# A change to a kernel

A Trainium2 kernel in Tile for eight cores. Each change is traced through the code before it is run; then its result is given, and at the end why.

## The inputs

From the reference program:

~~~python
D_MODEL = 2048
BATCH = 1
SEQ = 256
DEPTH = 2
N_MIXERS = 2
N_HEADS = 16
HEAD_DIM = D_MODEL // N_HEADS
Q_BLOCK = 128
CONV_WIDTH = 3
D_FF = 4 * D_MODEL
N_MOD = 6
RMS_EPS = 1e-6
FORGET_BIAS_CENTER = 3.0
kernel_name = 'fox_shortconv_hybrid_adaln'
_drawn_inputs = setup_float32
def setup_float32(seed: int = 0) -> dict:
    key = jax.random.key(0)
    ks = jax.random.split(key, 16)
    D = D_MODEL
    n_fox = (DEPTH + 1) // 2
    n_conv = DEPTH // 2
    nrm = lambda k, shape, fan_in, mult=1.0: jax.random.normal(k, shape, jnp.float32) * (mult * fan_in ** -0.5)
    return {
        'x': jax.random.normal(ks[0], (BATCH, SEQ, D), jnp.float32),
        'c': jax.random.normal(ks[1], (BATCH, D), jnp.float32),
        'ada_w': nrm(ks[2], (DEPTH, D, N_MOD * D), D, 0.5),
        'ada_b': 0.01 * jax.random.normal(ks[3], (DEPTH, N_MOD * D), jnp.float32),
        'norm_mix': 1.0 + 0.02 * jax.random.normal(ks[4], (DEPTH, D), jnp.float32),
        'norm_mlp': 1.0 + 0.02 * jax.random.normal(ks[5], (DEPTH, D), jnp.float32),
        'fox_w_in': nrm(ks[6], (n_fox, D, 3 * D + N_HEADS), D),
        'fox_b_f': FORGET_BIAS_CENTER + 0.1 * jax.random.normal(ks[7], (n_fox, N_HEADS), jnp.float32),
        'fox_w_out': nrm(ks[8], (n_fox, D, D), D),
        'conv_w_in': nrm(ks[9], (n_conv, D, 3 * D), D),
        'conv_w': nrm(ks[10], (n_conv, CONV_WIDTH, D), CONV_WIDTH),
        'conv_w_out': nrm(ks[11], (n_conv, D, D), D),
        'mlp_w_up': nrm(ks[12], (DEPTH, D, D_FF), D),
        'mlp_w_down': nrm(ks[13], (DEPTH, D_FF, D), D_FF),
        'final_norm': 1.0 + 0.02 * jax.random.normal(ks[14], (D,), jnp.float32),
    }
def setup_float32(seed=0):
    import zlib
    import numpy as np
    out = dict(_drawn_inputs(seed))
    spreads = {}
    factors = {'norm_mix': 4.547, 'norm_mlp': 4.27, 'fox_b_f': 64.0, 'final_norm': 7.657}
    for name, (base, spread) in spreads.items():
        noise = np.random.default_rng([zlib.crc32(name.encode()), seed]).standard_normal(out[name].shape)
        drawn = base * np.exp(spread * noise) if base else spread * noise
        out[name] = __import__('jax').numpy.asarray(drawn.astype(out[name].dtype))
    for name, factor in factors.items():
        out[name] = (out[name] * factor).astype(out[name].dtype)
    return out
def setup_inputs():
    return {k: jnp.asarray(v).astype(jnp.bfloat16) for k, v in setup_float32(0).items()}
~~~

## The kernel

This version passes the check below. Parts that the changes do not touch are left out, as marked.

~~~python
from concourse import mybir
import concourse.bass as bass
from concourse.masks import make_identity
from concourse.libnrt import PhysicalAddress, logical_to_physical_core_id, get_dma_mask_from_physical
BF = mybir.dt.bfloat16
HF = mybir.dt.float16
F32 = mybir.dt.float32
ALU = mybir.AluOpType
ACT = mybir.ActivationFunctionType
AX = mybir.AxisListType
GROUPS = [list(range(8))]
D = 2048
TH = 128
NH = 2
EPS = 1e-6
NEG = -1e30
RING = 16
DEPTH_Q = 4
FU = False
F0B = False
F1B = False
F2B = False
FY = False
def input_shard_spec():
    eight = ("core_a", "core_b", "hbm")
    return {
        "norm_mix": (None, eight),
        "norm_mlp": (None, eight),
        "final_norm": (eight,),
        "conv_w": (None, None, eight),
        "fox_w_out": (None, None, eight),
        "conv_w_out": (None, None, eight),
        "mlp_w_up": (None, None, eight),
        "mlp_w_down": (None, eight, None),
    }
class K:
    pass
def fused_send(tc, cc, sem, src_of, dst_of):
    same = src_of(0) is src_of(1)
    for arm in tc.SwitchCoreId([mybir.EngineType.Pool], n=256):
        me = arm.logical % 8
        base = arm.logical - me
        phys = [logical_to_physical_core_id(base + r, arm.node_id_4, trn_type="TRN2") for r in range(8)]
        mask = min(get_dma_mask_from_physical(arm.pa.phys, p) for p in phys)
        pas = [PhysicalAddress.from_phys(p) for p in phys]
        dst = [bass.Dst(dst_of(me), rid=pas[r].rid, pnc=pas[r].pnc, write_sem=sem.sem) for r in range(8)]
        if same:
            tr = [bass.RemoteDMATransfer(dma_engine_mask=mask, srcs=[src_of(0)], dsts=dst)]
        else:
            tr = [bass.RemoteDMATransfer(dma_engine_mask=mask, srcs=[src_of(r)], dsts=[dst[r]]) for r in range(8)]
        cc.remote_dma_fused(tr)
    return 64
def kernel(tc, ins, outs):
    nc = tc.nc
    out = outs[0]
    nc.scalar.preload_act_table_set("natural_log_exp_and_others")
    from contextlib import ExitStack
    with ExitStack() as es:
        cst = es.enter_context(tc.sbuf_pool(name="cst", bufs=1))
        ring = es.enter_context(tc.sbuf_pool(name="ring", bufs=RING))
        wk = es.enter_context(tc.sbuf_pool(name="wk", bufs=2))
        gp = es.enter_context(tc.sbuf_pool(name="gp", bufs=2))
        pmm = es.enter_context(tc.psum_pool(name="pmm", bufs=4))
        psm = es.enter_context(tc.psum_pool(name="psm", bufs=2))
        pat = es.enter_context(tc.psum_pool(name="pat", bufs=2))
        es.enter_context(tc.manual_schedule(engines={mybir.EngineType.PE, mybir.EngineType.DVE, mybir.EngineType.Activation}))
        def cols(ap2d, off, n):
            return ap2d[:, off:off + n].rearrange("(k p) f -> p k f", p=128)
        def dyn(ap2d, base, n=256):
            return ap2d[:, bass.ds(pid * n + base, n)].rearrange("(k p) f -> p k f", p=128)
        def ada_src(l, c):
            return dyn(ins["ada_w"][l], c * D)
        def up_src(l, j):
            return cols(ins["mlp_w_up"][l], 256 * j, 256)
        def down_src(l, j):
            return ins["mlp_w_down"][l][:, 512 * j:512 * j + 512].rearrange("(k p) f -> p k f", p=128)
        fw = ins["fox_w_in"][0]
        cw = ins["conv_w_in"][0]
        def make_plan(pid):
            A = lambda l, c: (("ada", l, c), ada_src(l, c))
            U = lambda l, j: (("up", l, j), up_src(l, j))
            Dn = lambda l, j: (("down", l, j), down_src(l, j))
            C = lambda i: (("conv", i), dyn(cw, i * D))
            F = lambda i: (("fox", i), dyn(fw, i * D))
            plan = [A(0, 0), A(0, 1), F(0), F(1), F(2), A(0, 2), A(0, 3), (("fox_out",), cols(ins["fox_w_out"][0], 0, 256)), A(0, 4)]
            plan += [U(0, j) for j in range(4)] + [A(0, 5)] + [Dn(0, j) for j in range(4)]
            plan += [A(1, 0), A(1, 1), C(1), C(2), C(0), (("conv_out",), cols(ins["conv_w_out"][0], 0, 256)), A(1, 2), A(1, 3), A(1, 4)]
            plan += [U(1, j) for j in range(4)] + [A(1, 5)] + [Dn(1, j) for j in range(4)]
            return plan
        PRE = ["xt", "xn", "xnT", "hT"]
# ... lines 91 to 101 left out
        def load_next():
            key, src = plan[state.next]
            kt, n = src.shape[1], src.shape[2]
            t = ring.tile([128, kt, n], BF, name="w", tag="w")
# ... lines 106 to 108 left out
            W[key] = t
# ... lines 110 to 114 left out
        def finish(key):
            used.add(key)
            order = PRE + [k for k, _ in plan]
            while state.done < len(order) and order[state.done] in used:
                state.done += 1
            pump()
        vec = cst.tile([48, 128], BF, name="vec")
        nc.vector.memset(vec[:], 0.0)
        ident_f = cst.tile([128, 128], F32, name="ident_f")
        make_identity(nc, ident_f[:])
        ident = cst.tile([128, 128], BF, name="ident")
        nc.vector.tensor_copy(ident[:], ident_f[:])
        ident_h = cst.tile([128, 128], HF, name="ident_h")
        nc.vector.tensor_copy(ident_h[:], ident_f[:])
        gpid = nc.gpsimd.partition_id()
        cvec = cst.tile([16, 128], BF, name="cvec")
        xt = ring.tile([128, NH, D], BF, name="xt", tag="w")
        xn_t = ring.tile([128, NH, D], HF, name="xn", tag="w")
        xnT = ring.tile([128, 16, 256], HF, name="xnT", tag="w")
        hT = ring.tile([128, 16, 256], HF, name="hT", tag="w")
# ... lines 135 to 146 left out
        for l in range(2):
            nc.gpsimd.dma_start(
                out=vec[12 * l:12 + 12 * l, :],
                in_=ins["ada_b"][l].rearrange("(c f) -> c f", f=D)[:, bass.ds(gpid * 256, 256)].rearrange("c (b p) -> c b p", p=128))
        NMIX, NMLP, NFIN, CONVW = 24, 28, 32, 34
        bft = cst.tile([128, 2], BF, name="bft")
        nc.gpsimd.dma_start(out=bft[:], in_=ins["fox_b_f"][:, bass.ds(gpid * 2, 2)].to_broadcast([128, 2]))
        load_next()
        load_next()
        wf = cst.tile([128, 16, 2], BF, name="wf")
        with nc.allow_non_contiguous_dma(reason="two forget columns"):
            nc.sync.dma_start(out=wf[:], in_=dyn(fw, 3 * D, 2))
        load_next()
        xown = cst.tile([128, NH, 256], BF, name="xown")
        nc.sync.dma_start(out=xown[:], in_=xin[:, bass.ds(pid * 256, 256)].rearrange("(h t) f -> t h f", t=128))
        pump()
        ones_f = cst.tile([128, 128], F32, name="ones_f")
        nc.vector.memset(ones_f[:], 1.0)
        ones_b = cst.tile([128, 1], BF, name="ones_b")
        nc.vector.memset(ones_b[:], 1.0)
        eps_t = cst.tile([128, 1], F32, name="eps_t")
        nc.vector.memset(eps_t[:], EPS)
        u0 = cst.tile([128, 256], BF, name="u0")
# ... lines 170 to 172 left out
        u1 = cst.tile([128, 256], BF, name="u1")
# ... lines 174 to 176 left out
        mask_f = cst.tile([128, 128], F32, name="mask_f")
# ... lines 178 to 180 left out
        mask = cst.tile([128, 128], BF, name="mask")
        nc.gpsimd.tensor_copy(mask[:], mask_f[:])
        cu = cst.tile([128, 2, 256 + 2], F32, name="cu")
        nc.gpsimd.memset(cu[:, :, 0:2], 0.0)
        cact = cst.tile([128, 16, 2], BF, name="cact")
        def activate_c():
            pc = psm.tile([128, 16], BF, name="pc", tag="ps")
            nc.tensor.transpose(pc[:], cvec[:], ident[0:16, 0:16])
            cT = cst.tile([128, 16], F32, name="cT")
            nc.vector.tensor_copy(cT[:], pc[:])
            csg = cst.tile([128, 16], F32, name="csg")
            nc.scalar.activation(csg[:], cT[:], ACT.Exp, scale=-1.0)
            nc.vector.tensor_scalar(csg[:], csg[:], 1.0, None, op0=ALU.add)
            nc.vector.reciprocal(csg[:], csg[:])
            nc.vector.tensor_mul(csg[:], csg[:], cT[:])
            nc.vector.tensor_copy(cact[:, :, 0], csg[:])
            nc.vector.tensor_sub(cact[:, :, 1], csg[:], cact[:, :, 0])
        vT = cst.tile([128, 48], F32, name="vT")
        def vectors():
            pv = psm.tile([128, 48], BF, name="pv", tag="ps")
            nc.tensor.transpose(pv[:], vec[:], ident[0:48, 0:48])
            nc.vector.tensor_copy(vT[:], pv[:])
        mods = {}
        def ada(l, c):
            w = W[("ada", l, c)]
            ps = psm.tile([128, 2, 2], F32, name="pada", tag="ps")
            for b in range(2):
                for k in range(16):
                    nc.tensor.matmul(ps[:, b, :], w[:, k, b * 128:(b + 1) * 128], cact[:, k, :],
                                     start=(k == 0), stop=(k == 15))
            m = cst.tile([128, 2], F32, name="mod%d%d" % (l, c))
            nc.vector.tensor_add(m[:], ps[:, :, 0], vT[:, 12 * l + 2 * c:12 * l + 2 * c + 2])
            nc.vector.tensor_add(m[:], ps[:, :, 1], m[:])
            mods[l, c] = m
            finish(("ada", l, c))
        def gain_scale(l, c, row, name):
            a = cst.tile([128, 2], F32, name=name)
            nc.vector.scalar_tensor_tensor(a[:], mods[l, c][:], 1.0, vT[:, row:row + 2], op0=ALU.add, op1=ALU.mult)
            return a
        def exchange(dst, src, pattern, kind, h, fused=False):
            with tc.collective(replica_groups=GROUPS, shared_outs=[dst], sems=1, stream="h%d" % h) as cc:
                (r,) = cc.sems
                if fused and kind == "repeat":
                    if kind == "repeat":
                        inc = fused_send(tc, cc, r, lambda q: src, lambda me: dst[:, me])
                    else:
                        inc = fused_send(tc, cc, r, lambda q: src[:, q, :], lambda me: dst[:, me, :])
                else:
                    inc = cc.remote_dma_broadcast_einops(dst, src, remote_sem=r, **{kind: pattern})
                cc.wait_inc(r, inc, acquire=[dst])
        xinv = {}
        def xstats(h, part=None):
            if part == 1:
                nc.vector.tensor_scalar(xn_t[:, h, :], xt[:, h, :], xinv[h][:], None, op0=ALU.mult)
                return
            ssq = wk.tile([128, 1], F32, name="ssq")
            junk = gp.tile([128, D], BF, name="junk", tag="dsend")
            nc.scalar.activation(junk[:], xt[:, h, :], ACT.Square, accum_out=ssq[:])
            lnv = wk.tile([128, 1], F32, name="lnv")
            nc.scalar.activation(lnv[:], ssq[:], ACT.Ln, bias=eps_t[:], scale=1.0 / D)
            inv = wk.tile([128, 1], F32, name="inv")
            nc.scalar.activation(inv[:], lnv[:], ACT.Exp, scale=-0.5)
            xinv[h] = inv
            if part is None:
                xstats(h, 1)
        def xtrans(h):
            for g in range(2):
                pt = pmm.tile([128, 8, 128], HF, name="pt", tag="mm")
                for k in range(8):
                    nc.tensor.transpose(pt[:, k, :], xn_t[:, h, (8 * g + k) * 128:(8 * g + k + 1) * 128], ident_h[:])
                eng = nc.vector.tensor_copy if g == 0 else nc.scalar.copy
                eng(xnT[:, 8 * g:8 * g + 8, h * TH:(h + 1) * TH], pt[:])
        def hmod(h):
            ts = slice(h * TH, (h + 1) * TH)
            for k in range(16):
                r, b = divmod(k, 2)
                sc, sh0 = ag0[:, r, b:b + 1], ag0[:, r, 2 + b:3 + b]
                if k % 4 == 3:
                    nc.gpsimd.tensor_scalar(hT[:, k, ts], xnT[:, k, ts], sc, sh0, op0=ALU.mult, op1=ALU.add)
                elif k % 2 == 0:
                    nc.vector.tensor_scalar(hT[:, k, ts], xnT[:, k, ts], sc, sh0, op0=ALU.mult, op1=ALU.add)
                else:
                    nc.scalar.activation(hT[:, k, ts], xnT[:, k, ts], ACT.Identity, scale=sc, bias=sh0)
        xres = [None, None]
        def residual():
            pr = pmm.tile([128, 2, 256], BF, name="pr", tag="mm")
            for h in range(NH):
                for b in range(2):
                    nc.tensor.transpose(pr[:, b, h * TH:(h + 1) * TH], xown[:, h, b * 128:(b + 1) * 128], ident[:])
# ... lines 270 to 286 stand in the diff
                nc.vector.tensor_copy(kT[:, :, ts], ps[:])
            if h == 1:
                finish(("fox", i))
        def proj_v(h):
            ts = slice(h * TH, (h + 1) * TH)
            w = W[("fox", 2)]
            ps = pmm.tile([128, 256], F32, name="pvv", tag="mm")
            for k in range(16):
                nc.tensor.matmul(ps[:], hT[:, k, ts], w[:, k, :], start=(k == 0), stop=(k == 15))
            nc.scalar.copy(vv[:, h, :], ps[:])
            if h == 1:
                finish("hT")
                finish(("fox", 2))
        def forget(h):
            ts = slice(h * TH, (h + 1) * TH)
            ps = psm.tile([128, 2], F32, name="pfg", tag="ps")
            for k in range(16):
                nc.tensor.matmul(ps[:], hT[:, k, ts], wf[:, k, :], start=(k == 0), stop=(k == 15))
            z = wk.tile([128, 2], F32, name="z")
            nc.vector.tensor_add(z[:], ps[:], bft[:])
            az = wk.tile([128, 2], F32, name="az")
            nc.scalar.activation(az[:], z[:], ACT.Abs)
            nc.scalar.activation(az[:], az[:], ACT.Exp, scale=-1.0)
            nc.scalar.activation(az[:], az[:], ACT.Ln, bias=1.0)
            lf = wk.tile([128, 2], F32, name="lf")
            nc.vector.scalar_tensor_tensor(lf[:], z[:], 0.0, az[:], op0=ALU.min, op1=ALU.subtract)
            lw = lf[:].rearrange("p (b o) -> p b o", o=1).to_broadcast([128, 2, 128])
            nc.vector.tensor_copy(lfb[:, h, 0], lw)
            nc.vector.tensor_sub(lfb[:, h, 1], lw, lfb[:, h, 0])
        pn_ = {}
        def scores(h):
            nk = (h + 1) * TH
            ts = slice(h * TH, (h + 1) * TH)
            ps = pat.tile([128, 2, 256], F32, name="psc", tag="pa")
            for hd in range(2):
                s = ps[:, hd, 0:nk]
                for e in range(2):
                    nc.tensor.matmul(s, lfb[:, 0, e, hd, :], u0[:, 0:nk], start=(e == 0), stop=False)
                    if h == 1:
                        nc.tensor.matmul(s, lfb[:, 1, e, hd, :], u1[:, 0:nk], start=False, stop=False)
                nc.tensor.matmul(ps[:, hd, ts], ident[:], mask[:], start=False, stop=False)
                nc.tensor.matmul(s, qT[:, hd, ts], kT[:, hd, 0:nk], start=False, stop=True)
            mx = wk.tile([128, 2], F32, name="mx")
            nc.vector.reduce_max(mx[:], ps[:, :, 0:nk], axis=AX.X)
            nc.vector.tensor_scalar(mx[:], mx[:], -1.0, None, op0=ALU.mult)
            pexp = wk.tile([128, 2, 256], HF, name="pexp")
            sm = wk.tile([128, 2], F32, name="sm")
            for hd in range(2):
                nc.scalar.activation(pexp[:, hd, 0:nk], ps[:, hd, 0:nk], ACT.Exp, bias=mx[:, hd:hd + 1],
                                     accum_out=sm[:, hd:hd + 1])
            nc.vector.reciprocal(sm[:], sm[:])
            pn = wk.tile([128, 2, 256], HF, name="pn")
            for hd in range(2):
                nc.vector.tensor_scalar(pn[:, hd, 0:nk], pexp[:, hd, 0:nk], sm[:, hd:hd + 1], None, op0=ALU.mult)
            pn_[h] = pn
        pTs_ = {}
        def ptrans(h):
            pn = pn_[h]
            pT = pat.tile([128, 2, 2, 128], HF, name="pTp", tag="pa")
            pTs = wk.tile([128, 2, 2, 128], HF, name="pTs")
            for hd in range(2):
                for kb in range(h + 1):
                    nc.tensor.transpose(pT[:, hd, kb, :], pn[:, hd, kb * TH:(kb + 1) * TH], ident_h[:])
            nc.vector.tensor_copy(pTs[:, :, 0:h + 1, :], pT[:, :, 0:h + 1, :])
            pTs_[h] = pTs
        def pv_send(h, fused):
            pTs = pTs_[h]
            po = pat.tile([128, 2, TH], F32, name="po", tag="pa")
            for hd in range(2):
                for kb in range(h + 1):
                    nc.tensor.matmul(po[:, hd, :], vv[:, kb, hd * 128:(hd + 1) * 128], pTs[:, hd, kb, :],
                                     start=(kb == 0), stop=(kb == h))
            o = gp.tile([128, 2, TH], HF, name="osend", tag="osend")
            nc.vector.tensor_copy(o[:], po[:])
# ... lines 361 to 394 stand in the diff
            nc.vector.tensor_scalar(dg[:], ident_f[:], inv[:], None, op0=ALU.mult)
            return dg
        def inv_bcast(dg):
            ps = psm.tile([128, 128], F32, name="pib", tag="ps")
            nc.tensor.matmul(ps[:], ones_f[:], dg[:], start=True, stop=True)
            ib = wk.tile([128, 128], F32, name="ib")
            nc.scalar.copy(ib[:], ps[:])
            return ib
        def mixer_out(key, src, gate, h, l):
            w = W[key]
            ps = pmm.tile([128, 2, TH], F32, name="pwo", tag="mm")
            xn = cst.tile([128, 2, TH], F32, name="xmid%d_%d" % (l, h), tag="xmid%d" % h)
            for b in range(2):
                for k in range(16):
                    nc.tensor.matmul(ps[:, b, :], w[:, k, b * 128:(b + 1) * 128], src[:, k // 2, k % 2, :], start=(k == 0), stop=(k == 15))
            for b in range(2):
                nc.vector.scalar_tensor_tensor(xn[:, b, :], ps[:, b, :], gate[:, b:b + 1], xres[h][:, b, :],
                                               op0=ALU.mult, op1=ALU.add)
# ... lines 413 to 452 stand in the diff
            return rg
        def reduce(l, h, rg, gate):
            ps = pmm.tile([128, 2, TH], F32, name="prd", tag="mm")
            for r in range(8):
                nc.tensor.matmul(ps[:].rearrange("p b t -> p (b t)"), ident[:], rg[:, r, :], start=(r == 0), stop=(r == 7))
            xn = cst.tile([128, 2, TH], F32, name="xend%d_%d" % (l, h), tag="xend%d" % h)
            for b in range(2):
# ... lines 460 to 476 stand in the diff
            exchange(yg[:], y[:], "R p b t -> S p R b t", "repeat", h, fused)
            return yg
        grow = cst.tile([128, 256], F32, name="grow")
        frow = cst.tile([128, 256], F32, name="frow")
        def row_of(dst, v):
            ps = pmm.tile([128, 2, 128], F32, name="prow", tag="mm")
            for b in range(2):
                dg = wk.tile([128, 128], F32, name="dgr", tag="dg")
# ... lines 485 to 531 stand in the diff
        vectors()
        ada(0, 0)
        ada(0, 1)
        a0 = gain_scale(0, 1, NMIX, "a0")
        am = cst.tile([128, 4], F32, name="am")
        nc.vector.tensor_copy(am[:, 0:2], a0[:])
        nc.vector.tensor_copy(am[:, 2:4], mods[0, 0][:])
        ag0 = cst.tile([128, 8, 4], F32, name="ag0")
        exchange(ag0[:], am[:], "R p f -> S p R f", "repeat", 0)
        xstats(1, 0)
# ... lines 542 to 554 stand in the diff
        proj_qk(1, 1)
        residual()
        scores(1)
        proj_v(0)
        ptrans(0)
        ada(0, 2)
        og0 = pv_send(0, FU)
        proj_v(1)
        ptrans(1)
# ... lines 564 to 577 stand in the diff
                self.us = [wk.tile([128, 8, TH], BF, name="u", tag="u") for _ in range(2)]
                self.ds = [gp.tile([128, 16, TH], BF, name="dsend", tag="dsend") for _ in range(2)]
                self.ib = [None, None]
            def up(self, h, j, g, last):
                if j == 0:
                    dg = diag_inv(g)
                ps = proj_mm(("up", self.l, j), g, last)
                if j == 0:
                    self.ib[h] = inv_bcast(dg)
                up_evac(ps, self.ib[h], self.us[h], j)
            def down(self, h, j, last):
                down(self.l, h, j, self.us[h], self.ds[h], last)
            def send(self, h):
                return dsend(self.ds[h], h, False)
        M = MLP(0)
        for j in range(4):
            M.up(0, j, g0, False)
            M.up(1, j, g1, True)
        ada(0, 5)
        for j in range(4):
            M.down(0, j, False)
        rg0 = M.send(0)
# ... lines 600 to 670 stand in the diff
~~~

## The check

Each version is built for the chip and then run in the instruction-level simulator with its race detector on. The run must end, and the outputs must be finite and agree with the reference within bounds. A version can fail by a data race, a semaphore race, a deadlock, NaN or inf, wrong values, a read of memory that it has not written, or a refusal by the build. The simulator fills memory that was never written with NaN and refuses most reads of bytes that still belong to an earlier tile. Tile gives a tile its slot at its first write; tiles of one tag take their slots in the order in which the code first writes them, while other ready work may be reordered; a deadlock over slots is found when the kernel is built. The race detector takes semaphore waits and drains, with what follows from them, as order. Queue order serves between TensorE's matmuls and transposes, except in the row-tile case below; on another engine it does not order a compute instruction's write after an earlier compute instruction's read, whatever the distance. It also counts as data races, when nothing orders them, two engines on one PSUM bank and 32-partition quadrant, reads included; two matmuls from different row tiles of one tiling mode into one bank and quadrant; and two Pool instructions in which different Q7 cores both read or both write the same 16 partitions, the cores being counted from each operand's start partition. A wait on an engine's compute instruction covers its earlier compute instructions. Most reads of SBUF or PSUM bytes last written under another tensor's name are refused, padding included.

## Change 1, to the kernel above

~~~diff
--- before.py
+++ after.py
@@ -270,17 +270,19 @@
             for h in range(NH):
                 xres[h] = cst.tile([128, 2, TH], F32, name="xres0_%d" % h)
                 nc.vector.tensor_copy(xres[h][:], pr[:, :, h * TH:(h + 1) * TH])
-        qT = cst.tile([128, 2, 256], HF, name="qT")
-        kT = cst.tile([128, 2, 256], HF, name="kT")
-        vv = cst.tile([128, NH, 256], HF, name="vv")
+        qT = cst.tile([128, 2, 256], HF, name="qT", tag="qT")
+        kT = cst.tile([128, 2, 256], HF, name="kT", tag="kT")
+        vv = cst.tile([128, NH, 256], HF, name="vv", tag="vv")
         lfb = cst.tile([128, NH, 2, 2, 128], BF, name="lfb")
-        def proj_qk(i, h):
+        def proj_qk(i, h, between=None):
             ts = slice(h * TH, (h + 1) * TH)
             w = W[("fox", i)]
             ps = pmm.tile([128, 2, TH], F32, name="pqk", tag="mm")
             for b in range(2):
                 for k in range(16):
                     nc.tensor.matmul(ps[:, b, :], w[:, k, b * 128:(b + 1) * 128], hT[:, k, ts], start=(k == 0), stop=(k == 15))
+                if b == 0 and between is not None:
+                    between()
             if i == 0:
                 nc.scalar.mul(qT[:, :, ts], ps[:], float(128 ** -0.5))
             else:
@@ -361,34 +363,37 @@
             og = gp.tile([128, 8, 2, TH], HF, name="og%d" % h, tag="ex", bufs=4)
             exchange(og[:], o[:], "R p b t -> S p R b t", "repeat", h, fused)
             return og
-        def sumsq(xn):
-            sq = wk.tile([128, 2, TH], BF, name="sq")
-            nc.scalar.activation(sq[:], xn[:], ACT.Square)
+        sq_, ss_ = {}, {}
+        def square(h):
+            sq = wk.tile([128, 2, TH], BF, name="sq", tag="sq")
+            nc.scalar.activation(sq[:], xres[h][:], ACT.Square)
+            sq_[h] = sq
+        def sumsq(h):
             ps = psm.tile([128, 1], F32, name="pss", tag="ps")
             for b in range(2):
-                nc.tensor.matmul(ps[:], sq[:, b, :], ones_b[:], start=(b == 0), stop=(b == 1))
-            m = gp.tile([128, 2, TH + 2], BF, name="msg")
-            nc.vector.tensor_copy(m[:, 0, TH + 1:TH + 2], ps[:])
-            nc.vector.tensor_sub(m[:, 1, TH + 1:TH + 2], ps[:], m[:, 0, TH + 1:TH + 2])
-            return m
-        def msend(m, xn, h, a, sh, fused):
-            for b in range(2):
-                nc.vector.tensor_scalar(m[:, b, 0:TH], xn[:, b, :], a[:, b:b + 1], None, op0=ALU.mult)
-            if sh is None:
-                nc.vector.memset(m[:, :, TH:TH + 1], 0.0)
-            else:
-                nc.vector.tensor_copy(m[:, :, TH:TH + 1], sh[:].rearrange("p (b o) -> p b o", o=1))
-            g = gp.tile([128, 16, TH + 2], BF, name="g%d" % h, tag="g")
+                nc.tensor.matmul(ps[:], sq_[h][:, b, :], ones_b[:], start=(b == 0), stop=(b == 1))
+            ss_[h] = ps
+        def msend(h, a, sh, fused=False):
+            m = gp.tile([128, 2, TH + 4], BF, name="msg", tag="msg")
+            for b in range(2):
+                nc.vector.tensor_scalar(m[:, b, 0:TH], xres[h][:, b, :], a[:, b:b + 1], None, op0=ALU.mult)
+            nc.vector.tensor_copy(m[:, :, TH:TH + 1], sh[:].rearrange("p (b o) -> p b o", o=1))
+            nc.vector.tensor_copy(m[:, 0, TH + 2:TH + 4].bitcast(F32), ss_[h][:])
+            g = gp.tile([128, 16, TH + 4], BF, name="g%d" % h, tag="g")
             exchange(g[:].rearrange("p (r b) t -> p r b t", b=2), m[:], "R p b t -> S p R b t", "repeat", h, fused)
             return g
+        def inv_of(ssum):
+            lnv = wk.tile([128, 1], F32, name="lnv2")
+            n = ssum.shape[0]
+            nc.scalar.activation(lnv[0:n], ssum, ACT.Ln, bias=eps_t[0:n], scale=1.0 / D)
+            inv = wk.tile([128, 1], F32, name="inv2")
+            nc.scalar.activation(inv[0:n], lnv[0:n], ACT.Exp, scale=-0.5)
+            return inv
         def token_inv(g):
             ss = wk.tile([128, 1], F32, name="ss")
-            nc.vector.reduce_sum(ss[:], g[:, :, TH + 1:TH + 2].rearrange("p k o -> p (k o)"), axis=AX.X)
-            lnv = wk.tile([128, 1], F32, name="lnv2")
-            nc.scalar.activation(lnv[:], ss[:], ACT.Ln, bias=eps_t[:], scale=1.0 / D)
-            inv = wk.tile([128, 1], F32, name="inv2")
-            nc.scalar.activation(inv[:], lnv[:], ACT.Exp, scale=-0.5)
-            return inv
+            part = g[:].rearrange("p (r b) t -> p r b t", b=2)[:, :, 0, TH + 2:TH + 4].bitcast(F32)
+            nc.vector.reduce_sum(ss[:], part, axis=AX.XY)
+            return inv_of(ss[:])
         def diag_inv(g):
             inv = token_inv(g)
             dg = wk.tile([128, 128], F32, name="dg")
@@ -413,40 +418,39 @@
             xres[h] = xn
             if h == 1:
                 finish(key)
-        def proj_mm(key, g, last):
+        def proj_mm(key, g, last, between=None):
             w = W[key]
             ps = pmm.tile([128, 2, TH + 1], F32, name="pup", tag="mm")
             for b in range(2):
                 for k in range(16):
                     nc.tensor.matmul(ps[:, b, :], w[:, k, b * 128:(b + 1) * 128], g[:, k, 0:TH + 1],
                                      start=(k == 0), stop=(k == 15))
+                if b == 0 and between is not None:
+                    between()
             if last:
                 finish(key)
             return ps
+        def times_inv(ps, ib, name):
+            t = wk.tile([128, 2, TH], F32, name=name)
+            nc.vector.tensor_mul(t[:], ps[:, :, 0:TH], ib[:].rearrange("p (o t) -> p o t", o=1).to_broadcast([128, 2, TH]))
+            return t
         def up_evac(ps, ib, u, j):
-            for b in range(2):
-                t = wk.tile([128, TH], F32, name="t1")
-                nc.vector.tensor_mul(t[:], ps[:, b, 0:TH], ib[:])
-                t2 = wk.tile([128, TH], F32, name="t2")
-                nc.vector.tensor_scalar(t2[:], t[:], ps[:, b, TH:TH + 1], 0.0, op0=ALU.add, op1=ALU.max)
-                nc.scalar.activation(u[:, 2 * j + b, :], t2[:], ACT.Square)
-        def conv_evac(ps, ib, i):
-            z = wk.tile([128, 2, TH], F32, name="cz%d" % i)
-            for b in range(2):
-                nc.vector.tensor_mul(z[:, b, :], ps[:, b, 0:TH], ib[:])
-                nc.vector.tensor_scalar(z[:, b, :], z[:, b, :], ps[:, b, TH:TH + 1], None, op0=ALU.add)
-            return z
-        def down(l, h, j, u, s, last):
+            t = times_inv(ps, ib, "t1")
+            t2 = wk.tile([128, 2, TH], F32, name="t2")
+            for b in range(2):
+                nc.vector.tensor_scalar(t2[:, b, :], t[:, b, :], ps[:, b, TH:TH + 1], 0.0, op0=ALU.add, op1=ALU.max)
+            nc.scalar.activation(u[:, 2 * j:2 * j + 2, :], t2[:], ACT.Square)
+        def down(l, h, j, u, s, last, t0=0, tn=TH):
             w = W[("down", l, j)]
-            ps = pmm.tile([128, 4, TH], F32, name="pdn", tag="mm")
-            for b in range(4):
-                for k in range(8):
-                    nc.tensor.matmul(ps[:, b, :], w[:, k, b * 128:(b + 1) * 128], u[:, k, :],
-                                     start=(k == 0), stop=(k == 7))
+            for q in range(2):
+                ps = pmm.tile([128, 2, TH], F32, name="pdn", tag="mm")
+                for b in range(2):
+                    for k in range(8):
+                        nc.tensor.matmul(ps[:, b, 0:tn], w[:, k, (2 * q + b) * 128:(2 * q + b + 1) * 128], u[:, k, t0:t0 + tn],
+                                         start=(k == 0), stop=(k == 7))
+                (nc.scalar.copy, nc.vector.tensor_copy)[q](s[:, 4 * j + 2 * q:4 * j + 2 * q + 2, 0:tn], ps[:, :, 0:tn])
             if last:
                 finish(("down", l, j))
-            nc.scalar.copy(s[:, 4 * j:4 * j + 2, :], ps[:, 0:2, :])
-            nc.vector.tensor_copy(s[:, 4 * j + 2:4 * j + 4, :], ps[:, 2:4, :])
         def dsend(s, h, fused):
             rg = gp.tile([128, 8, 256], BF, name="rg%d" % h, tag="ex", bufs=4)
             exchange(rg[:], s[:].rearrange("p (r b) t -> p r (b t)", b=2), "R p S f -> S p R f", "rearrange", h, fused)
@@ -460,17 +464,34 @@
                 nc.vector.scalar_tensor_tensor(xn[:, b, :], ps[:, b, :], gate[:, b:b + 1], xres[h][:, b, :],
                                                op0=ALU.mult, op1=ALU.add)
             xres[h] = xn
-        def conv_gate(h, pz):
+        cst_ = {}
+        def conv_c(h, ps, ib):
+            t = times_inv(ps, ib, "t1")
+            z = wk.tile([128, 2, TH], F32, name="czc")
+            for b in range(2):
+                nc.vector.tensor_scalar(z[:, b, :], t[:, b, :], ps[:, b, TH:TH + 1], None, op0=ALU.add)
+            cst_["z"] = z
+        def conv_u(h, ps, ib):
+            t = times_inv(ps, ib, "t1")
+            z = cst_["z"]
+            o0 = h * TH
+            acc = wk.tile([128, 2, TH], F32, name="acc")
+            for b in range(2):
+                nc.vector.scalar_tensor_tensor(cu[:, b, 2 + o0:2 + o0 + TH], t[:, b, :], ps[:, b, TH:TH + 1], z[:, b, :],
+                                               op0=ALU.add, op1=ALU.mult)
+            for b in range(2):
+                nc.vector.tensor_scalar(acc[:, b, :], cu[:, b, o0:o0 + TH], vT[:, CONVW + b:CONVW + 1 + b], None, op0=ALU.mult)
+                for t_ in (1, 2):
+                    nc.vector.scalar_tensor_tensor(acc[:, b, :], cu[:, b, o0 + t_:o0 + t_ + TH],
+                                                   vT[:, CONVW + 2 * t_ + b:CONVW + 2 * t_ + b + 1],
+                                                   acc[:, b, :], op0=ALU.mult, op1=ALU.add)
+            cst_["acc"] = acc
+        def conv_b(h, ps, ib):
+            t = times_inv(ps, ib, "t1")
             y = gp.tile([128, 2, TH], BF, name="ysend", tag="osend")
-            nc.gpsimd.tensor_mul(cu[:, :, 2 + h * TH:2 + (h + 1) * TH], pz[1][:], pz[2][:])
-            for b in range(2):
-                acc = wk.tile([128, TH], F32, name="acc")
-                o0 = h * TH
-                nc.vector.tensor_scalar(acc[:], cu[:, b, o0:o0 + TH], vT[:, CONVW + b:CONVW + 1 + b], None, op0=ALU.mult)
-                for t in (1, 2):
-                    nc.vector.scalar_tensor_tensor(acc[:], cu[:, b, o0 + t:o0 + t + TH], vT[:, CONVW + 2 * t + b:CONVW + 2 * t + b + 1],
-                                                   acc[:], op0=ALU.mult, op1=ALU.add)
-                nc.vector.tensor_mul(y[:, b, :], acc[:], pz[0][:, b, :])
+            for b in range(2):
+                nc.vector.scalar_tensor_tensor(y[:, b, :], t[:, b, :], ps[:, b, TH:TH + 1], cst_["acc"][:, b, :],
+                                               op0=ALU.add, op1=ALU.mult)
             return y
         def ysend(h, y, fused):
             yg = gp.tile([128, 8, 2, TH], BF, name="yg%d" % h, tag="ex", bufs=4)
@@ -485,47 +506,43 @@
                 nc.vector.tensor_scalar(dg[:], ident_f[:], v[:, b:b + 1], None, op0=ALU.mult)
                 nc.tensor.matmul(ps[:, b, :], ones_f[:], dg[:], start=True, stop=True)
             nc.vector.tensor_copy(dst[:], ps[:].rearrange("p b t -> p (b t)"))
-        def xmid_rows(h):
+        def xmid_rows(h, t0, tn, tag):
             ps = pmm.tile([128, 2, 128], F32, name="pxm", tag="mm")
             for b in range(2):
-                nc.tensor.transpose(ps[:, b, :], xres[h][:, b, :], ident_f[:])
-            t = wk.tile([128, 256], F32, name="xrow", tag="cz1")
-            nc.vector.tensor_copy(t[:], ps[:].rearrange("p b t -> p (b t)"))
+                nc.tensor.transpose(ps[0:tn, b, :], xres[h][:, b, t0:t0 + tn], ident_f[:])
+            t = cst.tile([128, 256], F32, name="xrow_%s" % tag, tag=tag)
+            nc.vector.tensor_copy(t[0:tn], ps[0:tn].rearrange("p b t -> p (b t)"))
             return t
-        def last_reduce(h, rg, xrow):
+        def tail_send(s, tn, h):
+            rg = gp.tile([128, 8, 2, tn], BF, name="rgt%d" % h, tag="ex", bufs=4)
+            exchange(rg[:].rearrange("p r b t -> p r (b t)"), s.rearrange("p (r b) t -> p r (b t)", b=2),
+                     "R p S f -> S p R f", "rearrange", h)
+            return rg
+        def last_reduce(h, rg, xrow, tn):
             ps = pmm.tile([128, 256], F32, name="plr", tag="mm")
             for b in range(2):
                 for r in range(8):
-                    nc.tensor.matmul(ps[:, b * 128:(b + 1) * 128], rg[:, r, b * 128:(b + 1) * 128], ident[:],
+                    nc.tensor.matmul(ps[0:tn, b * 128:(b + 1) * 128], rg[:, r, b, :], ident[:],
                                      start=(r == 0), stop=(r == 7))
-            xf = wk.tile([128, 256], F32, name="xf", tag="cz0")
-            nc.vector.tensor_mul(xf[:], ps[:], grow[:])
-            nc.vector.tensor_add(xf[:], xf[:], xrow[:])
-            m = gp.tile([128, 258], BF, name="fmsg", tag="msg")
+            xf = wk.tile([128, 256], F32, name="xf")
+            nc.vector.tensor_mul(xf[0:tn], ps[0:tn], grow[0:tn])
+            nc.vector.tensor_add(xf[0:tn], xf[0:tn], xrow[0:tn])
+            m = gp.tile([128, 260], BF, name="fmsg", tag="msg")
             sq = wk.tile([128, 256], BF, name="fsq", tag="sq")
-            ssq = wk.tile([128, 1], F32, name="fss")
-            nc.scalar.activation(sq[:], xf[:], ACT.Square, accum_out=ssq[:])
-            nc.vector.tensor_mul(m[:, 0:256], xf[:], frow[:])
-            nc.vector.tensor_copy(m[:, 256:257], ssq[:])
-            nc.vector.tensor_sub(m[:, 257:258], ssq[:], m[:, 256:257])
-            g = gp.tile([128, 8, 258], BF, name="fg%d" % h, tag="g")
-            exchange(g[:], m[:], "R p f -> S p R f", "repeat", h)
+            nc.scalar.activation(sq[0:tn], xf[0:tn], ACT.Square, accum_out=m[0:tn, 256:258].bitcast(F32))
+            nc.vector.tensor_mul(m[0:tn, 0:256], xf[0:tn], frow[0:tn])
+            g = gp.tile([128, 8, 260], BF, name="fg", tag="g")
+            exchange(g[0:tn], m[0:tn], "R p f -> S p R f", "repeat", h)
             return g
-        def final(h, g):
+        def final(row0, tn, g, queues):
             ss = wk.tile([128, 1], F32, name="ss")
-            nc.vector.reduce_sum(ss[:], g[:, :, 256:258], axis=AX.XY)
-            lnv = wk.tile([128, 1], F32, name="lnv2")
-            nc.scalar.activation(lnv[:], ss[:], ACT.Ln, bias=eps_t[:], scale=1.0 / D)
-            inv = wk.tile([128, 1], F32, name="inv2")
-            nc.scalar.activation(inv[:], lnv[:], ACT.Exp, scale=-0.5)
+            nc.vector.reduce_sum(ss[0:tn], g[0:tn, :, 256:258].bitcast(F32), axis=AX.XY)
+            inv = inv_of(ss[0:tn])
             ot = ring.tile([128, 8, 256], BF, name="ot", tag="w")
             for q in range(2):
-                if q == 0:
-                    nc.vector.tensor_scalar(ot[:, 0:4, :], g[:, 0:4, 0:256], inv[:], None, op0=ALU.mult)
-                else:
-                    nc.scalar.activation(ot[:, 4:8, :], g[:, 4:8, 0:256], ACT.Copy, scale=inv[:])
-                (nc.sync, nc.scalar)[q].dma_start(out=out[0, h * TH:(h + 1) * TH, 1024 * q:1024 * q + 1024],
-                                                 in_=ot[:, 4 * q:4 * q + 4, :].rearrange("p r f -> p (r f)"))
+                nc.vector.tensor_scalar(ot[0:tn, 4 * q:4 * q + 4, :], g[0:tn, 4 * q:4 * q + 4, 0:256], inv[0:tn], None, op0=ALU.mult)
+                queues[q].dma_start(out=out[0, row0:row0 + tn, 1024 * q:1024 * q + 1024],
+                                    in_=ot[0:tn, 4 * q:4 * q + 4, :].rearrange("p r f -> p (r f)"))
         activate_c()
         xstats(0)
         xtrans(0)
@@ -542,13 +559,14 @@
         hmod(0)
         xstats(1, 1)
         finish("xt")
-        proj_qk(0, 0)
-        xtrans(1)
-        finish("xn")
+        def second_half():
+            xtrans(1)
+            finish("xn")
+            hmod(1)
+            finish("xnT")
+        proj_qk(0, 0, second_half)
+        proj_qk(1, 0)
         forget(0)
-        hmod(1)
-        finish("xnT")
-        proj_qk(1, 0)
         proj_qk(0, 1)
         scores(0)
         forget(1)
@@ -564,14 +582,16 @@
         ada(0, 3)
         og1 = pv_send(1, FU)
         mixer_out(("fox_out",), og0, mods[0, 2], 0, 0)
+        square(0)
         ada(0, 4)
-        m0 = sumsq(xres[0])
         a = gain_scale(0, 4, NMLP, "amlp0")
         sh = mods[0, 3]
-        g0 = msend(m0, xres[0], 0, a, sh, False)
+        sumsq(0)
+        g0 = msend(0, a, sh)
         mixer_out(("fox_out",), og1, mods[0, 2], 1, 0)
-        m1 = sumsq(xres[1])
-        g1 = msend(m1, xres[1], 1, a, sh, F0B)
+        square(1)
+        sumsq(1)
+        g1 = msend(1, a, sh)
         class MLP:
             def __init__(self, l):
                 self.l = l
@@ -600,71 +620,76 @@
         M.down(1, 0, True)
         M.down(1, 1, True)
         reduce(0, 0, rg0, mods[0, 5])
+        square(0)
         ada(1, 0)
+        sumsq(0)
         ada(1, 1)
         a = gain_scale(1, 1, NMIX + 2, "amix1")
         sh = mods[1, 0]
+        g0 = msend(0, a, sh)
         M.down(1, 2, True)
-        m0 = sumsq(xres[0])
-        g0 = msend(m0, xres[0], 0, a, sh, False)
         M.down(1, 3, True)
         rg1 = M.send(1)
         dg0 = diag_inv(g0)
-        pz0, pz1 = {}, {}
         ps = proj_mm(("conv", 1), g0, False)
         ib0 = inv_bcast(dg0)
-        pz0[1] = conv_evac(ps, ib0, 1)
+        conv_c(0, ps, ib0)
+        ps = proj_mm(("conv", 2), g0, False)
+        conv_u(0, ps, ib0)
         reduce(0, 1, rg1, mods[0, 5])
-        ps = proj_mm(("conv", 2), g0, False)
-        pz0[2] = conv_evac(ps, ib0, 2)
-        m1 = sumsq(xres[1])
-        g1 = msend(m1, xres[1], 1, a, sh, F1B)
-        ps = proj_mm(("conv", 0), g0, False)
-        pz0[0] = conv_evac(ps, ib0, 0)
-        y0 = conv_gate(0, pz0)
-        yg0 = ysend(0, y0, FY)
+        square(1)
+        ps = proj_mm(("conv", 0), g0, False, lambda: sumsq(1))
+        g1 = msend(1, a, sh)
+        yg0 = ysend(0, conv_b(0, ps, ib0), False)
+        row_of(frow, vT[:, NFIN:NFIN + 2])
+        ada(1, 2)
         dg1 = diag_inv(g1)
         ps = proj_mm(("conv", 1), g1, True)
         ib1 = inv_bcast(dg1)
-        pz1[1] = conv_evac(ps, ib1, 1)
+        conv_c(1, ps, ib1)
         ps = proj_mm(("conv", 2), g1, True)
-        pz1[2] = conv_evac(ps, ib1, 2)
-        ps = proj_mm(("conv", 0), g1, True)
-        pz1[0] = conv_evac(ps, ib1, 0)
-        y1 = conv_gate(1, pz1)
-        yg1 = ysend(1, y1, FY)
-        ada(1, 2)
+        conv_u(1, ps, ib1)
         mixer_out(("conv_out",), yg0, mods[1, 2], 0, 1)
+        square(0)
         ada(1, 3)
-        row_of(frow, vT[:, NFIN:NFIN + 2])
-        m0 = sumsq(xres[0])
+        sumsq(0)
         ada(1, 4)
         a = gain_scale(1, 4, NMLP + 2, "amlp1")
         sh = mods[1, 3]
-        g0 = msend(m0, xres[0], 0, a, sh, False)
-        mixer_out(("conv_out",), yg1, mods[1, 2], 1, 1)
-        xr0 = xmid_rows(0)
-        m1 = sumsq(xres[1])
-        g1 = msend(m1, xres[1], 1, a, sh, F2B)
+        g0 = msend(0, a, sh)
+        ps = proj_mm(("conv", 0), g1, True)
+        yg1 = ysend(1, conv_b(1, ps, ib1), False)
+        xr0 = xmid_rows(0, 0, TH, "qT")
         M = MLP(1)
         M.up(0, 0, g0, False)
         M.up(0, 1, g0, False)
+        mixer_out(("conv_out",), yg1, mods[1, 2], 1, 1)
+        square(1)
         M.up(0, 2, g0, False)
+        sumsq(1)
+        g1 = msend(1, a, sh)
         M.up(0, 3, g0, False)
+        xr1 = xmid_rows(1, 0, 64, "kT")
+        xr2 = xmid_rows(1, 64, 64, "vv")
         for j in range(4):
             M.up(1, j, g1, True)
         ada(1, 5)
-        row_of(grow, mods[1, 5])
-        xr1 = xmid_rows(1)
         for j in range(4):
             M.down(0, j, False)
-        rg0 = M.send(0)
-        M.down(1, 0, True)
-        M.down(1, 1, True)
-        g0 = last_reduce(0, rg0, xr0)
-        M.down(1, 2, True)
-        M.down(1, 3, True)
-        rg1 = M.send(1)
-        final(0, g0)
-        g1 = last_reduce(1, rg1, xr1)
-        final(1, g1)
+        rg0 = tail_send(M.ds[0][:], TH, 0)
+        row_of(grow, mods[1, 5])
+        both = M.ds[1][:].rearrange("p k t -> p (k t)").rearrange("p (i k t) -> p i k t", i=2, k=16)
+        sb = [both[:, i] for i in range(2)]
+        for j in range(4):
+            down(1, 1, j, M.us[1], sb[0], False, 0, 64)
+        rg1 = tail_send(sb[0], 64, 1)
+        g0 = last_reduce(0, rg0, xr0, TH)
+        for j in range(3):
+            down(1, 1, j, M.us[1], sb[1], True, 64, 64)
+        g1 = last_reduce(1, rg1, xr1, 64)
+        down(1, 1, 3, M.us[1], sb[1], True, 64, 64)
+        rg2 = tail_send(sb[1], 64, 0)
+        final(0, TH, g0, (nc.sync, nc.sync))
+        g2 = last_reduce(0, rg2, xr2, 64)
+        final(TH, 64, g1, (nc.sync, nc.sync))
+        final(TH + 64, 64, g2, (nc.sync, nc.scalar))
~~~

### Trace

1. The diff, hunk by hunk.
 - Hunk 1: `qT`, `kT`, `vv` get own tags in `cst` (bufs=1); `proj_qk` takes a `between` callback between its two column groups.
 - Hunk 2: `sumsq` splits into `square`, `sumsq` and `msend`; `msg` and `g` rows widen from TH+2 to TH+4; the sum of squares travels as one F32 in two BF elements; `inv_of` is new; `token_inv` reduces over 8 strided F32 values.
 - Hunk 3: `proj_mm` takes `between`; evacuations work on both `b` at once; `down` uses two PSUM tiles `[128, 2, TH]` and a token range.
 - Hunk 4: the conv gate becomes `conv_c`, `conv_u`, `conv_b`, and the Pool multiply goes.
 - Hunk 5: `xmid_rows`, `tail_send`, `last_reduce` and `final` take row ranges; `fmsg` widens to 260, under tag `msg`; `xrow` goes under tags `qT`, `kT`, `vv`.
 - Hunks 6 to 8: the main sequence is reordered, and the last half is split into two 64-token parts.

2. Tags of hunk 1. `qT` is 2·256·2 = 1024 bytes per partition, and `xrow` is 256·4 = 1024 bytes. `xmid_rows(0, 0, TH, "qT")` comes long after `scores(1)`, the last reader of `qT`; `vv` is last read in `pv_send(1, FU)`. Are bytes left over from `kT` read through `xr1`? The write is `t[0:tn]` and the read is `xrow[0:tn]`, with tn = 64 in both. No stale byte is touched.

3. `proj_qk(0, 0, second_half)`. At b = 0, 16 matmuls fill columns 0 to 127 of the `pqk` bank and finish with `stop=(k == 15)`. Then `xtrans(1)` takes two `mm` slots of four, each 8·128·2 = 2048 bytes, and `hmod(1)` fills `hT[:, k, 128:256]`. Next b = 1 starts with `start=True`. The Trainium skill's PSUM page says that this clears written-bits over the bank and not data, and group b = 0 is already complete, so its sums stay. `xtrans(1)` needs `xn_t` of half 1, written by `xstats(1, 1)` before. Nothing goes wrong here.

4. PSUM slots of `ss_[h]`. This tile stays live from `sumsq` to `msend`. In layer 1 the order is `ada(1, 0)`, `sumsq(0)`, `ada(1, 1)`, `msend(0, a, sh)`. With two `ps` slots: `ada(1, 0)` takes A, `pss` takes B, and the second `ada` takes A after the DVE adds of the first. The DVE then reaches the copy from B. For `lambda: sumsq(1)` the earlier `pib` was already evacuated into `ib0`. For `M.up(0, 2, ...)`, `sumsq(1)`, `msend(1, ...)`, no `ps` tile comes between. No cycle appears.

5. `between` in `proj_mm`: `sumsq(1)` writes another bank than `pup`, and group b = 0 has ended. `square(1)` precedes it on ACT. Clean.

6. The new message: is every byte that goes out written? `m` is `[128, 2, 132]` BF. The writes are:
 - `m[:, b, 0:TH]`: elements 0 to 127 of both rows.
 - `m[:, :, TH:TH + 1]`: element 128 of both rows.
 - `m[:, 0, TH + 2:TH + 4].bitcast(F32)`: elements 130 and 131 of row 0 only.
 Element 129 of both rows and elements 130, 131 of row 1 have no writer. The send is `exchange(..., m[:], ...)`, which names all 264 elements. In bytes, 258–259 and 522–527 of the slot are read unwritten. The removed code had width TH+2 and wrote element TH+1 in both rows, so its message was complete.

7. Do consumers use those elements? `proj_mm` reads `g[:, k, 0:TH + 1]`, elements 0 to 128. `token_inv` reads `[:, :, 0, TH + 2:TH + 4]`, row 0 only. Arithmetic therefore never meets the gap, and the values stay right. The transfer itself still reads the gap, and a read of memory that the version has not written counts as a failure.

8. Does another tile of tag `msg` write those bytes first? The tag holds only `msg` (528 bytes) and `fmsg` (520 bytes), with two slots. `fmsg` comes after all six `msg` tiles. The first `msend(0, a, sh)` in layer 0 thus finds the gap written by nobody under this name.

9. `fmsg` has the same gap. `m` is `[128, 260]`; the ACT accumulator writes `m[0:tn, 256:258].bitcast(F32)`, and the DVE writes 0 to 255. Elements 258 and 259, bytes 516–519, have no writer. `exchange(g[0:tn], m[0:tn], ...)` reads them. In the slot these bytes are row 1, elements 126 and 127 of an earlier `msg`, as (516 − 264)/2 = 126. They were last written under another tensor's name, and such a read is refused, padding included.

10. Alignment of the F32 views: element 130 is byte 260 and element 256 is byte 512, both multiples of 4. Row 1 starts at byte 264. In `g`, the step between `r` is 264 BF, 132 F32, so `reduce_sum` over XY adds eight values. These operands meet the SBUF page's element-alignment rule.

11. `down` and the tail. For q = 0 ACT copies one `pdn` tile, and for q = 1 the DVE copies another, in separate banks. `both` splits 2048 elements into two blocks of 16·64; the copies write `0:tn` = 64 of each `k`, four per `j` over j = 0 to 3, so all of `sb[0]` and `sb[1]` is written. `rgt` is sent full. In `last_reduce`, `rg[:, r, b, :]` is `[128, 64]` and gives `ps[0:64, ...]`. The third `fg` needs the slot of the first, whose reader `final(0, TH, g0, ...)` is issued before. No fault there.

12. Conv. `conv_u(0)` writes `cu[:, b, 2:130]` and half 1 writes 130 to 257 after it; half 1 reads from 128, written by half 0. `cst_["acc"]` of half 0 is consumed by `conv_b(0, ...)` before half 1 writes its own. Ring: `("conv", 0)` finishes after `ada(1, 4)`, holding the in-order prefix at conv 0, conv_out and three `ada` weights, fewer than 16 slots. `pump` is left out, so only the count is taken.

13. Weighing. Steps 6 and 9 find the same kind of fault twice, on every schedule: the transfers name padding that the tile's own writes do not cover. The layer-0 message comes first, with never-written bytes; the final message comes later, with bytes of an earlier tile. Values would agree otherwise. The forecast is a refused read of unwritten or stale memory.

Verdict before the run: it reads memory that it has not written, or goes out of bounds (chance of passing: 8 in 100).

### Result

The version read memory that it had not written, or went out of bounds.

~~~text
concourse.bass_interp.WorkerFailure: Worker process crashed during simulation: 1 (exit code 1), 4 (exit code 1), 6 (exit code 1), 7 (exit code 1), 8 (exit code 1)
Worker 1 raised RuntimeError: Attempt to read data for sbuf tensor msg_947 (id: 100) accessed memory that's partially uninitialized
(The other workers' errors are in this exception's `raised`, and on stderr.)
~~~

## Trying a fix

Step 6 found it: `msg` in the message is the tile of `msend`, whose row widened to `TH + 4` keeps elements 129 of both rows and 130, 131 of row 1 unwritten under the send. Step 9's twin, `fmsg` elements 258 and 259, is mended too.

~~~diff
--- before.py
+++ after.py
@@ -379,4 +379,6 @@
                 nc.vector.tensor_scalar(m[:, b, 0:TH], xres[h][:, b, :], a[:, b:b + 1], None, op0=ALU.mult)
             nc.vector.tensor_copy(m[:, :, TH:TH + 1], sh[:].rearrange("p (b o) -> p b o", o=1))
+            nc.vector.memset(m[:, :, TH + 1:TH + 2], 0.0)
+            nc.vector.memset(m[:, 1, TH + 2:TH + 4], 0.0)
             nc.vector.tensor_copy(m[:, 0, TH + 2:TH + 4].bitcast(F32), ss_[h][:])
             g = gp.tile([128, 16, TH + 4], BF, name="g%d" % h, tag="g")
@@ -531,4 +533,5 @@
             sq = wk.tile([128, 256], BF, name="fsq", tag="sq")
             nc.scalar.activation(sq[0:tn], xf[0:tn], ACT.Square, accum_out=m[0:tn, 256:258].bitcast(F32))
+            nc.vector.memset(m[0:tn, 258:260], 0.0)
             nc.vector.tensor_mul(m[0:tn, 0:256], xf[0:tn], frow[0:tn])
             g = gp.tile([128, 8, 260], BF, name="fg", tag="g")
~~~

All 264 elements of each `msg` and all 260 of each `fmsg` row in `0:tn` now have a writer of their own tile before the send. The memsets touch only elements that nothing else writes, so they add no overlap, no tile and no space. The risk is a second fault behind the early stop: the 64-row exchanges, the reuse of tag `g` or the reordered tail have not yet run. The trace finds none there. Chance of passing: 82 in 100.

The patched version produced NaN or inf.

~~~text
concourse.bass_interp.WorkerFailure: Worker process crashed during simulation: 6 (exit code 1), 8 (exit code 1)
Worker 6 raised bass_rust.NonfiniteError: msg_947 has 2 nan elements, 0.005918560606060606%
(The other workers' errors are in this exception's `raised`, and on stderr.)
~~~

### A second try, on top of the first

The first fault is gone; one it hid shows: 2 elements of `msg` read as NaN. The share fits: 2 of 128 · 264 = 33792 is 0.0059186 percent. The tile is BF, yet `m[:, 0, TH + 2:TH + 4].bitcast(F32)` stores a float32. Seen as BF, its low mantissa half is an arbitrary 16-bit pattern; with bits 7 to 14 all ones and any of bits 0 to 6 set, it is NaN, about 254 patterns of 65536, with 128 sums per message. That the workers differ fits data-dependent bits. `fmsg` has the same slip in `accum_out=m[0:tn, 256:258].bitcast(F32)`. The sum can travel as finite BF elements that keep most of its precision: the removed lines' rounded value plus remainder, in the same two places, with both readers adding the two. A float32 message would double the payload.

~~~diff
--- before.py
+++ after.py
@@ -381,5 +381,6 @@
             nc.vector.memset(m[:, :, TH + 1:TH + 2], 0.0)
             nc.vector.memset(m[:, 1, TH + 2:TH + 4], 0.0)
-            nc.vector.tensor_copy(m[:, 0, TH + 2:TH + 4].bitcast(F32), ss_[h][:])
+            nc.vector.tensor_copy(m[:, 0, TH + 2:TH + 3], ss_[h][:])
+            nc.vector.tensor_sub(m[:, 0, TH + 3:TH + 4], ss_[h][:], m[:, 0, TH + 2:TH + 3])
             g = gp.tile([128, 16, TH + 4], BF, name="g%d" % h, tag="g")
             exchange(g[:].rearrange("p (r b) t -> p r b t", b=2), m[:], "R p b t -> S p R b t", "repeat", h, fused)
@@ -394,5 +395,5 @@
         def token_inv(g):
             ss = wk.tile([128, 1], F32, name="ss")
-            part = g[:].rearrange("p (r b) t -> p r b t", b=2)[:, :, 0, TH + 2:TH + 4].bitcast(F32)
+            part = g[:].rearrange("p (r b) t -> p r b t", b=2)[:, :, 0, TH + 2:TH + 4]
             nc.vector.reduce_sum(ss[:], part, axis=AX.XY)
             return inv_of(ss[:])
@@ -532,5 +533,8 @@
             m = gp.tile([128, 260], BF, name="fmsg", tag="msg")
             sq = wk.tile([128, 256], BF, name="fsq", tag="sq")
-            nc.scalar.activation(sq[0:tn], xf[0:tn], ACT.Square, accum_out=m[0:tn, 256:258].bitcast(F32))
+            ssq = wk.tile([128, 1], F32, name="fss")
+            nc.scalar.activation(sq[0:tn], xf[0:tn], ACT.Square, accum_out=ssq[0:tn])
+            nc.vector.tensor_copy(m[0:tn, 256:257], ssq[0:tn])
+            nc.vector.tensor_sub(m[0:tn, 257:258], ssq[0:tn], m[0:tn, 256:257])
             nc.vector.memset(m[0:tn, 258:260], 0.0)
             nc.vector.tensor_mul(m[0:tn, 0:256], xf[0:tn], frow[0:tn])
@@ -540,5 +544,5 @@
         def final(row0, tn, g, queues):
             ss = wk.tile([128, 1], F32, name="ss")
-            nc.vector.reduce_sum(ss[0:tn], g[0:tn, :, 256:258].bitcast(F32), axis=AX.XY)
+            nc.vector.reduce_sum(ss[0:tn], g[0:tn, :, 256:258], axis=AX.XY)
             inv = inv_of(ss[0:tn])
             ot = ring.tile([128, 8, 256], BF, name="ot", tag="w")
~~~

Every message element is now a rounded number, so a finite sum cannot show as NaN, and the readers add 16 BF values into a float32, as the kernel before the change did. Message widths and slots stay; `fss` brings back two slots of one float32 per partition in `wk`. The ACT square is now waited for by the DVE in `last_reduce`, which closes no cycle. What remains is the tail, still not run. Chance of passing: 84 in 100.

The patched version passed the check.

The pass confirms that the BF pairs end the NaN report and that the reordered tail runs, though the patched version was not run on a chip. It ends both reports without order beyond the data's own. It gives up the unrounded F32 word: a rounded value and a rounded remainder travel instead. The `fmsg` memset and the `fmsg` pair were never tested alone, so neither is proven necessary.

## Why change 1 failed

Two rules of the check decide the case. The first refuses a send like `msend`'s `"repeat"` exchange when it reads bytes its tile never wrote; the old width TH+2, with column TH+1 written in both rows, had kept `msend` clear of it. The second wants finite values, judged here as the BF elements that the exchange reads: a float32 laid over two BF elements has a low half that can look like NaN, however ordinary the sum. The removed lines met it by sending a rounded BF value and its remainder.

Only the checker objects to either: `proj_mm` reads `g[:, k, 0:TH + 1]`, and before the second patch `token_inv` and `final` read the halves together again as F32, so no arithmetic used the gap or a half by itself. The patches therefore only quiet the check; they mend no wrong result.

The trace in hindsight. The forecast was right. Step 6 decided it, and its byte ranges recount: row 1 starts at byte 264, its element 129 at byte 522, and the tile ends at 528. Step 8 holds too: six `msg` tiles precede `fmsg` in the tag, so no other tile had written the gap first.

Step 9, the gap in `fmsg`, was mended before a run could reach it, so no run shows that refusal. Step 10 checked only the alignment and the step of the F32 views and the count that `reduce_sum` adds. The trace did not ask whether F32 halves held in a BF tile could look like NaN, and the first try's run showed that they do. Step 12's ring count rests on the left-out `pump`; the patched version met no deadlock.

To carry over. When a message tile is widened to carry a packed F32 word, list every element of each row that some instruction writes, and compare that with the whole range the exchange reads, alignment padding and the unused row included. Then ask what each half of the packed word looks like in the dtype in which the exchange reads it.
